# A change to a kernel

A Trainium2 kernel in Tile. Each change is traced through the code before it is run; then its result is given, and at the end why.

## The inputs

From the reference program:

~~~python
D_MODEL = 1024
BATCH = 1
SEQ = 1024
DEPTH = 1
A_HEADS = D_MODEL // 128
A_HEAD_DIM = 64
A_WIDTH = A_HEADS * A_HEAD_DIM
A_PATTERNS = ((128, 1), (512, 4), (2048, 16))
BLK = 128
NEG = -1e30
B_HEADS = D_MODEL // 256
B_EXPAND = 128
B_HEAD_V = 128
B_WIDTH_K = B_HEADS * B_EXPAND
B_WIDTH = B_HEADS * B_HEAD_V
B_CHUNK = 64
FFN_HIDDEN = ((8 * D_MODEL // 3 + 255) // 256) * 256
PLE_DIM = 256
EPS = 1e-6
IN_SIZES = (A_WIDTH, A_WIDTH, A_WIDTH,
            B_WIDTH_K, B_WIDTH_K, B_WIDTH, B_WIDTH,
            D_MODEL, D_MODEL)
IN_TOTAL = sum(IN_SIZES)
IN_SPLITS = [int(s) for s in np.cumsum(IN_SIZES)[:-1]]
kernel_name = "hybrid_dilated_attn_hgrn2_gated_merge"
_first_inputs = setup_inputs
_narrow_inputs = setup_inputs
_drawn_inputs = setup_inputs
def setup_inputs(seed: int = 0) -> dict:
    key = jax.random.key(seed)
    ks = jax.random.split(key, 20)
    nrm = lambda k, shape, fan_in: jax.random.normal(k, shape, jnp.float32) * (fan_in ** -0.5)
    gain = lambda k, shape: 1.0 + 0.01 * jax.random.normal(k, shape, jnp.float32)
    return {
        "x": jax.random.normal(ks[0], (BATCH, SEQ, D_MODEL), jnp.float32),
        "p": jax.random.normal(ks[1], (DEPTH, BATCH, SEQ, PLE_DIM), jnp.float32),
        "norm_mix": gain(ks[2], (DEPTH, D_MODEL)),
        "w_in": nrm(ks[3], (DEPTH, D_MODEL, IN_TOTAL), D_MODEL),
        "hg_lb": 0.1 * jax.random.normal(ks[4], (DEPTH + 1, B_WIDTH_K), jnp.float32),
        "hg_norm": gain(ks[5], (DEPTH, B_HEAD_V)),
        "w_a_up": nrm(ks[6], (DEPTH, A_WIDTH, D_MODEL), A_WIDTH),
        "w_b_up": nrm(ks[7], (DEPTH, B_WIDTH, D_MODEL), B_WIDTH),
        "w_out": nrm(ks[8], (DEPTH, D_MODEL, D_MODEL), D_MODEL),
        "norm_ffn": gain(ks[9], (DEPTH, D_MODEL)),
        "w_gu": nrm(ks[10], (DEPTH, D_MODEL, 2 * FFN_HIDDEN), D_MODEL),
        "w_down": nrm(ks[11], (DEPTH, FFN_HIDDEN, D_MODEL), FFN_HIDDEN),
        "norm_ple": gain(ks[12], (DEPTH, D_MODEL)),
        "w_pe": nrm(ks[13], (DEPTH, PLE_DIM, D_MODEL), PLE_DIM),
        "w_pg": nrm(ks[14], (DEPTH, D_MODEL, D_MODEL), D_MODEL),
        "norm_final": gain(ks[15], (D_MODEL,)),
    }
def setup_inputs(seed=0):
    import zlib
    import numpy as np
    out = dict(_first_inputs(seed))
    spreads = {}
    factors = {}
    for name, (base, spread) in spreads.items():
        noise = np.random.default_rng([zlib.crc32(name.encode()), seed]).standard_normal(out[name].shape)
        drawn = base * np.exp(spread * noise) if base else spread * noise
        out[name] = __import__('jax').numpy.asarray(drawn.astype(out[name].dtype))
    for name, factor in factors.items():
        out[name] = (out[name] * factor).astype(out[name].dtype)
    return out
def setup_inputs(seed=0):
    out = dict(_narrow_inputs(seed))
    wider = {'norm_mix': 8.82, 'hg_norm': 12.0, 'norm_ffn': 9.75, 'norm_ple': 12.0, 'norm_final': 6.44}
    for name, times in wider.items():
        mean = out[name].mean()
        out[name] = (mean + times * (out[name] - mean)).astype(out[name].dtype)
    return out
def setup_inputs(seed=0):
    import zlib
    import numpy as np
    out = dict(_drawn_inputs(seed))
    spreads = {}
    factors = {'norm_ple': 3.035}
    for name, (base, spread) in spreads.items():
        noise = np.random.default_rng([zlib.crc32(name.encode()), seed]).standard_normal(out[name].shape)
        drawn = base * np.exp(spread * noise) if base else spread * noise
        out[name] = __import__('jax').numpy.asarray(drawn.astype(out[name].dtype))
    for name, factor in factors.items():
        out[name] = (out[name] * factor).astype(out[name].dtype)
    return out
~~~

## The kernel

This version passes the check below. Parts that the changes do not touch are left out, as marked.

~~~python
import math
from collections import deque
from contextlib import ExitStack
import numpy as np
import concourse.bass as bass
import concourse.tile as tile
from concourse import mybir
from concourse._compat import with_exitstack
F32 = mybir.dt.float32
F32R = mybir.dt.float32r
U8 = mybir.dt.uint8
AF = mybir.ActivationFunctionType
ALU = mybir.AluOpType
PSUM = bass.MemoryType.PSUM
DRAM = bass.MemoryType.DRAM
P = 128
S = 1024
D = 1024
KD = D // P
NTOK = S // P
AW = 512
NPAIR = 4
HB = 4
FH = 2816
NF = FH // P
GROUPS = (8, 7, 7)
WARM = 12
FILL_A, SCALE_A = (2, 2, 2, 0), (1.2, 1.2, 1.2, 1.2)
FILL_B, SCALE_B = (2, 0, 2, 8), (2.5, 2.5, 2.5, 2.5)
EPS = 1e-6
LEVELS = (64, 32, 16, 8, 4, 2, 1)
V_MIX, V_FFN, V_PLE, V_FIN, V_LB0, V_LB1, V_HGN = 0, 8, 16, 24, 32, 36, 40
NVEC = 41
class Ring:
    count = 0
    def __init__(self, pool, tags):
        self.pool, self.tags, self.n = pool, list(tags), 0
    def next(self, shape, dtype, name):
        tag = self.tags[self.n % len(self.tags)]
        self.n += 1
        Ring.count += 1
        return self.pool.tile(list(shape), dtype, tag=tag, name=f"{name}_{Ring.count}")
class Filler:
    def __init__(self):
        self.queue, self.credit = deque(), 0.0
    def add(self, gen):
        self.queue.append(gen)
        return gen
    def step(self):
        gen = self.queue[0]
        try:
            return next(gen)
        except StopIteration:
            self.queue.popleft()
            return 0.0
    def run(self, us):
        self.credit += us
        while self.queue and self.credit > 0:
            self.credit -= self.step()
        if not self.queue:
            self.credit = 0.0
    def finish(self, gen=None):
        while self.queue if gen is None else gen in self.queue:
            self.step()
    def along(self, chain, scale):
        for us in chain:
            self.run(us * scale)
def drain(gen):
    for _ in gen:
        pass
@with_exitstack
def block_kernel(ctx: ExitStack, tc: tile.TileContext, a: dict, out: bass.AP):
    nc = tc.nc
    pe, dve, act, pool = nc.tensor, nc.vector, nc.scalar, nc.gpsimd
    cp = ctx.enter_context(tc.tile_pool(name="cp", bufs=1))
    sm = ctx.enter_context(tc.tile_pool(name="sm", bufs=8))
    sb = ctx.enter_context(tc.tile_pool(name="sb", bufs=1))
    ps = ctx.enter_context(tc.tile_pool(name="ps", bufs=1, space=PSUM))
    dr = ctx.enter_context(tc.tile_pool(name="dr", bufs=1, space=DRAM))
    def ring(ids):
        return Ring(sb, [f"s{i}" for i in ids])
    def half_ring(ids):
        return Ring(sb, [f"h{i}" for i in ids])
    def pring(*tags):
        return Ring(ps, tags)
    ident = cp.tile([P, P], F32, name="ident")
    ones = cp.tile([P, P], F32, name="ones")
    lmask = cp.tile([P, len(LEVELS), P // 2], U8, name="lmask")
    vec = cp.tile([P, NVEC], F32, name="vec")
    eps = cp.tile([P, 1], F32, name="eps")
    dve.memset(ones, 1.0)
    dve.memset(eps, EPS)
    def f32(t):
        return t.bitcast(F32)
    RAW, HI, LO = ring(range(0, 3)), ring(range(3, 6)), ring(range(6, 9))
    def weight(src, shape, hi_ring=None, lo_ring=None):
        raw = RAW.next(shape, F32, "wr")
        nc.sync.dma_start(raw, src)
        hi = (hi_ring or HI).next(shape, F32R, "wh")
        lo = (lo_ring or LO).next(shape, F32R, "wl")
        pool.tensor_scalar(hi, raw, 1.0, 0.0, ALU.mult, ALU.add)
        dve.tensor_sub(lo, raw, f32(hi))
        return hi, lo
    def weight_parts(src, shape):
        raw, hi, lo = RAW.next(shape, F32, "wr"), HI.next(shape, F32R, "wh"), LO.next(shape, F32R, "wl")
        def part(j):
            ks = slice(4 * j, 4 * j + 4)
            nc.sync.dma_start(raw[:, ks], src[:, ks])
            pool.tensor_scalar(hi[:, ks], raw[:, ks], 1.0, 0.0, ALU.mult, ALU.add)
            dve.tensor_sub(lo[:, ks], raw[:, ks], f32(hi)[:, ks])
        return (hi, lo), part
    def gemm_steps(dst, w, x, c0, n, ks):
        hi, lo = w
        for k in ks:
            xh, xl = x[k]
            pe.matmul(dst, hi[:, k, :], xh[:, c0 : c0 + n], start=(k == ks[0]), stop=False)
            pe.matmul(dst, hi[:, k, :], xl[:, c0 : c0 + n], start=False, stop=False)
            pe.matmul(dst, lo[:, k, :], xh[:, c0 : c0 + n], start=False, stop=(k == ks[-1]))
            yield 3 * 0.214 * n / 512
    def gemm(*args):
        drain(gemm_steps(*args))
    def newton(y, acc, tmp):
        dve.tensor_mul(tmp, y, y)
        dve.scalar_tensor_tensor(tmp, tmp, -0.5, acc, op0=ALU.mult, op1=ALU.mult)
        dve.scalar_tensor_tensor(y, tmp, 1.5, y, op0=ALU.add, op1=ALU.mult)
    def rstd_rep(dst, sq, bank, inv, t1, t2, first=True):
        pe.matmul(bank, ones, sq, start=first, stop=True)
        act.activation(dst, bank, AF.Abs_reciprocal_sqrt, bias=eps, scale=inv)
        act.activation(t1, bank, AF.Identity, bias=eps, scale=inv)
        newton(dst, t1, t2)
    def split_gain(src, gcol, hi, lo):
        act.activation(hi, src, AF.Identity, scale=vec[:, gcol : gcol + 1])
        dve.scalar_tensor_tensor(lo, src, vec[:, gcol : gcol + 1], f32(hi), op0=ALU.mult, op1=ALU.subtract)
    H = ring(range(9, 25))
    SQ = ring([48])
    MS = pring("pt0", "pt1")
    TMP = ring([37, 38])
    w_q0, part_q = weight_parts(a["w_in"][0], [P, KD, P])
    w_k0, part_k = weight_parts(a["w_in"][1], [P, KD, P])
    XR, SQT = ring(range(25, 33)), ring(range(33, 37))
    halves = [slice(0, 512), slice(512, 1024)]
    xg = []
    sqs = SQ.next([P, S], F32, "sqs")
    nc.scalar.dma_start(vec, a["vec"])
    scratch = cp.tile([P, 1], F32, name="scratch")
    act.activation(scratch, eps, AF.Square)
    warm = MS.next([P, 512], F32, "warm")
    for _ in range(WARM):
        pe.matmul(warm[:, :P], ones, ones, start=True, stop=True)
    for k in range(KD):
        xr = XR.next([P, S], F32, "xr")
        h, l = H.next([P, S], F32R, "xh"), H.next([P, S], F32R, "xl")
        for c, cs in enumerate(halves if k == 0 else [slice(0, S)]):
            nc.sync.dma_start(xr[:, cs], a["xT"][k][:, cs])
            if k == 0 and c == 0:
                part_q(0)
            split_gain(xr[:, cs], V_MIX + k, h[:, cs], l[:, cs])
        xg.append((h, l))
        if k in (0, 1, 2):
            (lambda: part_k(0), lambda: part_q(1), lambda: part_k(1))[k]()
        if k == 0:
            act.activation(sqs, xr, AF.Square)
        else:
            sq = SQT.next([P, S], F32, "sq")
            act.activation(sq, xr, AF.Square)
            (pool if k % 2 else dve).tensor_add(sqs, sqs, sq)
    nc.sync.dma_start(ident, a["ident"])
    lm = ring([45]).next([P, len(LEVELS), P // 2], F32, "lm")
    nc.sync.dma_start(lm, a["lmask"])
    dve.tensor_copy(lmask, lm)
    NB = ring([47]).next([P, S], F32, "nb")
    nc.sync.dma_start(NB, a["nb"])
    RS = ring([46])
    rs = RS.next([P, S], F32, "rs")
    t1, t2 = TMP.next([P, S], F32, "t"), TMP.next([P, S], F32, "t")
    for c in range(2):
        cs = slice(c * 512, c * 512 + 512)
# ... lines 178 to 181 left out
    rn = cp.tile([P, NTOK], F32, name="rn")
    rna = cp.tile([P, NTOK], F32, name="rna")
    rnb = cp.tile([P, NTOK], F32, name="rnb")
# ... lines 185 to 187 left out
    MM = pring("b0", "b1", "b2", "sp", "ov")
    QK, VR, PR, PT = ring(range(25, 37)), ring(range(37, 41)), ring(range(41, 45)), ring([45, 48])
    EV, OT = half_ring([0, 1, 2]), half_ring([3])
    ya_dram = dr.tile([NPAIR, P, S], F32, name="ya_dram")
    yb_dram = dr.tile([HB, P, S], F32, name="yb_dram")
    sg_dram = dr.tile([16, P, S], F32, name="sg_dram")
    def proj_chunk(dst, w, c, scale=None):
        cs = slice(c * 512, c * 512 + 512)
        b = MM.next([P, 512], F32, "mm")
        yield from gemm_steps(b, w, xg, c * 512, 512, range(KD))
        if scale is None:
            dve.tensor_mul(dst, b, rs[:, cs])
        else:
            dve.scalar_tensor_tensor(dst, b, scale, rs[:, cs], op0=ALU.mult, op1=ALU.mult)
    def qk_gemm(p, res, wq=None, wk=None):
        halves = [(slice(64 * h, 64 * h + 64), slice(64 - 64 * h, 128 - 64 * h)) for h in range(2)]
        wq = wq or weight(a["w_in"][2 * p], [P, KD, P])
# ... lines 205 to 224 left out
    def nat_gemm(b, wts, t):
        ts_ = slice(t * P, (t + 1) * P)
        for k in range(KD):
            hi, lo = wts[k // 4]
            xh, xl = xg[k]
            pe.matmul(b, xh[:, ts_], hi[:, k % 4, :], start=(k == 0), stop=False)
            pe.matmul(b, xh[:, ts_], lo[:, k % 4, :], start=False, stop=False)
            pe.matmul(b, xl[:, ts_], hi[:, k % 4, :], start=False, stop=(k == KD - 1))
            yield 3 * 0.107
# ... lines 234 to 247 left out
    def gate_gemm(j):
        w = weight(a["w_in"][20 + j], [P, KD, P])
        for c in range(2):
            ev = EV.next([P, 512], F32, "gt")
            yield from proj_chunk(ev, w, c)
            nc.sync.dma_start(sg_dram[(j % 2) * 8 + j // 2][:, c * 512 : c * 512 + 512], ev)
    SEG = {1: (256,), 2: (256,), 3: (384,), 4: (512,), 5: (512, 256), 6: (512, 256), 7: (512, 384), 8: (512, 512)}
    def attend(p, h, qk, vs):
# ... lines 256 to 258 left out
        for g in range(2):
            rows = []
            for i in range(4 * g, 4 * g + 4):
                n = (i + 1) * P
                sp = ps.tile([P, S], F32, tag="sp", name=f"sp{p}{h}{i}")
# ... lines 264 to 270 left out
                m = sm.tile([P, 1], F32, tag="m", name="m")
                den = sm.tile([P, 1], F32, tag="den", name="den")
                rd = sm.tile([P, 1], F32, tag="rd", name="rd")
# ... lines 274 to 283 left out
            ov = ps.tile([P, 512], F32, tag="ov", name=f"ov{p}{h}{g}")
            nj = 4 * g + 4
            def pv(j, c0, pth):
                lv = vs[j // 2][:, j % 2, hh].rearrange("p a d -> p (a d)")
                pe.matmul(ov[:, c0:], lv, pth[:, 0, c0:], start=(j == 0), stop=False)
                pe.matmul(ov[:, c0:], lv, pth[:, 1, c0:], start=False, stop=(j == nj - 1))
            behind = None
            for j in range(nj):
                i0 = max(0, j - 4 * g)
                pt = ps.tile([P, 512], F32, tag=f"pt{j % 2}", name=f"pt{p}{h}{g}{j}")
# ... lines 294 to 309 left out
    HP = pring("sp", "pt0", "pt1", "ov")
    VN = ring(range(25, 29))
    FR, QR, GR, KR = ring([29, 30]), ring([31, 32]), ring([33, 34]), ring([35, 47])
    ER, AR = ring([38, 39, 40]), ring([41])
    QE, KE, KN, ST = ring([42]), ring([43]), ring([44]), ring([45])
    N1, N2, N3 = ring([48]), ring([36]), ring([37])
    lb, oml = cp.tile([P, HB], F32, name="lb"), cp.tile([P, HB], F32, name="oml")
    e0, e1 = cp.tile([P, HB], F32, name="e0"), cp.tile([P, HB], F32, name="e1")
# ... lines 318 to 327 left out
    def ib_gemm(half, vn):
        wts = [weight(a["w_ib"][half, j], [P, 4, 256]) for j in range(2)]
        vn += [VN.next([P, 4, 256], F32, "vn") for _ in range(2)]
        for t in range(NTOK):
            b = MM.next([P, 512], F32, "mm")[:, :256]
            yield from nat_gemm(b, wts, t)
            act.activation(vn[t // 4][:, t % 4, :], b, AF.Identity, scale=rn[:, t : t + 1])
# ... lines 335 to 357 left out
    def hg_head(hd, b, k, q, g, vn):
        v0 = (hd % 2) * P
        vch = lambda c: vn[c // 4][:, c % 4, v0 : v0 + P]
        b3 = b.rearrange("p (n t) -> p n t", n=NTOK)
        A = AR.next([P, NTOK, P], F32, "A")
# ... lines 363 to 372 left out
        def halves_of_blocks(hl):
            view = lambda t: t.rearrange("p (n two h) -> p n two h", two=2, h=hl)
            e = ER.next([P, S], F32, "e")
            ev, bv, kv, qv = view(e), view(b), view(k), view(q)
            ref = bv[:, :, 0, hl - 1 : hl].to_broadcast([P, S // (2 * hl), hl])
            dve.tensor_sub(ev[:, :, 0, :], ref, bv[:, :, 0, :])
            pool.tensor_sub(ev[:, :, 1, :], bv[:, :, 1, :], ref)
            act.activation(e, e, AF.Exp)
            dve.tensor_mul(ev[:, :, 0, :], ev[:, :, 0, :], kv[:, :, 0, :])
            pool.tensor_mul(ev[:, :, 1, :], ev[:, :, 1, :], qv[:, :, 1, :])
            return e
        ahead = [halves_of_blocks(hl) for hl in LEVELS[:2]]
        for l, hl in enumerate(LEVELS):
            e = ahead.pop(0)
            if l + 2 < len(LEVELS):
                ahead.append(halves_of_blocks(LEVELS[l + 2]))
            gp = HP.next([P, 512], F32, "g")
            right = e.rearrange("p (c n two h) -> p c n two h", c=NTOK, two=2, h=hl)[:, :, :, 1, :]
            for c in range(NTOK):
                pe.matmul(gp[:, c * 64 : c * 64 + 64], e[:, c * P : (c + 1) * P], right[:, c], start=True, stop=True)
            dve.copy_predicated(
                A.rearrange("p c (n two h) -> p c n two h", two=2, h=hl)[:, :, :, 1, :],
# ... lines 395 to 398 left out
        eb = sm.tile([P, NTOK], F32, tag="eb", name="eb")
        act.activation(eb, b3[:, :, P - 1], AF.Exp)
        ke = KE.next([P, S], F32, "ke")
        ke3 = ke.rearrange("p (n t) -> p n t", n=NTOK)
        pool.tensor_sub(ke3, b3[:, :, P - 1 : P].to_broadcast([P, NTOK, P]), b3)
        act.activation(ke, ke, AF.Exp)
        pool.tensor_mul(ke, ke, k)
# ... lines 406 to 411 left out
        for c in range(2):
            n = 4 if c == 0 else 3
            tp = HP.next([P, 512], F32, "g")
            for j in range(n):
                cs = slice((4 * c + j) * P, (4 * c + j + 1) * P)
                pe.transpose(tp[:, j * P : (j + 1) * P], ke[:, cs], ident)
            act.copy(kn[:, c * 512 : c * 512 + n * P], tp[:, : n * P])
            yield 1.0
        for c in range(2):
            n = 4 if c == 0 else 3
            dp = HP.next([P, 512], F32, "g")
            for j in range(n):
                ch = 4 * c + j
                cs = slice(ch * P, (ch + 1) * P)
                pe.matmul(dp[:, j * P : (j + 1) * P], kn[:, cs], vch(ch), start=True, stop=True)
                if ch == 0:
                    dve.tensor_copy(st[:, 1, :], dp[:, :P])
                else:
                    dve.scalar_tensor_tensor(
                        st[:, ch + 1, :], st[:, ch, :], eb[:, ch : ch + 1], dp[:, j * P : (j + 1) * P],
# ... lines 432 to 436 left out
        for c in range(2):
            op = HP.next([P, 512], F32, "g")
            for j in range(4):
                ch = 4 * c + j
                cs = slice(ch * P, (ch + 1) * P)
                pe.matmul(op[:, j * P : (j + 1) * P], vch(ch), A[:, ch, :], start=True, stop=(ch == 0))
                if ch:
                    pe.matmul(op[:, j * P : (j + 1) * P], st[:, ch, :], qe[:, cs], start=False, stop=True)
            cs = slice(c * 512, c * 512 + 512)
            act.activation(t1[:, cs], op, AF.Square)
# ... lines 447 to 451 left out
            )
        nc.sync.dma_start(yb_dram[hd], g)
    fill = Filler()
    gates = iter(range(16))
    def add_gates(n):
        for _, j in zip(range(n), gates):
            fill.add(gate_gemm(j))
    qk, vs = [], []
    drain(qk_gemm(0, qk, w_q0, w_k0))
    MM = pring("b0", "b1", "b2")
    drain(v_gemm(0, vs))
    for p in range(NPAIR):
        qk_next, vs_next, need = [], vs, None
        if p + 1 < NPAIR:
            need = fill.add(qk_gemm(p + 1, qk_next))
        else:
            hg0 = {}
            need = fill.add(hg_proj(0, hg0))
# ... lines 470 to 478 left out
    for hd in range(HB):
        hg_next, need = {}, None
        if hd + 1 < HB:
            need = fill.add(hg_proj(hd + 1, hg_next))
# ... lines 483 to 488 left out
    MM = pring("b0", "b1", "b2", "sp", "pt0", "pt1", "ov")
    def mm():
        return MM.next([P, 512], F32, "mm")
    def split(src, hr, lr):
        h, l = hr.next([P, S], F32R, "h"), lr.next([P, S], F32R, "l")
        act.copy(h, src)
        dve.tensor_sub(l, src, f32(h))
        return h, l
    YH, YW, SG = ring(range(25, 41)), ring([41, 42, 43, 44]), ring([45, 46, 47, 48])
    yx = []
    for j in range(8):
        yr = YW.next([P, S], F32, "yr")
        nc.sync.dma_start(yr, ya_dram[j] if j < 4 else yb_dram[j - 4])
        yx.append(split(yr, YH, YH))
    MH = ring(range(9, 25))
    mx = []
    for d in range(KD):
        w = weight(a["w_up"][d], [P, KD, P])
        sa, sb_ = SG.next([P, S], F32, "sa"), SG.next([P, S], F32, "sb")
        nc.sync.dma_start(sa, sg_dram[d])
        nc.sync.dma_start(sb_, sg_dram[8 + d])
        act.activation(sa, sa, AF.Sigmoid)
        act.activation(sb_, sb_, AF.Sigmoid)
        for c in range(2):
            cs = slice(c * 512, c * 512 + 512)
            for sg, k0 in ((sa, 0), (sb_, 4)):
                b = mm()
                gemm(b, w, yx, c * 512, 512, range(k0, k0 + 4))
                dve.tensor_mul(sg[:, cs], b, sg[:, cs])
        pool.tensor_add(sa, sa, sb_)
        mx.append(split(sa, MH, MH))
    x1_dram = dr.tile([KD, P, S], F32, name="x1_dram")
    act_dram = dr.tile([NF, P, S], F32, name="act_dram")
    def pair(r, name):
        return [r.next([P, 512], F32, name) for _ in range(2)]
    def square(d, c, x, sums, sq_ring, eng):
        if d == 0:
            act.activation(sums[c], x, AF.Square)
        else:
            sq = sq_ring.next([P, 512], F32, "sq")
            act.activation(sq, x, AF.Square)
            eng.tensor_add(sums[c], sums[c], sq)
    def token_scale(rs, sums, tmps):
        for c in range(2):
            rstd_rep(rs[c], sums[c], mm(), 1.0 / D, tmps[0], tmps[1])
    def block(slots, src):
        t = slots.next([P, 2, 512], F32R, "B")
        act.copy(t[:, 0], src)
        dve.tensor_sub(t[:, 1], src, f32(t)[:, 0])
        return t
    SUMS, RS2 = half_ring([0, 1]), half_ring([2, 3])
    XS, XG = ring([25, 26]), ring(range(27, 35))
    R11, RT1, R21 = ring(range(35, 39)), ring(range(39, 43)), ring(range(43, 47))
    RT2, RT3, RT4, R22 = (ring(range(9 + 4 * j, 13 + 4 * j)) for j in range(4))
    TT = ring([47, 48])
    sums = pair(SUMS, "sums")
    c0, c1 = halves
    xs, B11, T1, B21 = [], [], [], []
    for d in range(KD):
        x = XS.next([P, S], F32, "x1")
        nc.sync.dma_start(x, a["xT"][d])
        w = weight(a["w_out"][d], [P, KD, P])
        for cs in halves:
            b = mm()
            gemm(b, w, mx, cs.start, 512, range(KD))
            dve.tensor_add(x[:, cs], b, x[:, cs])
        nc.sync.dma_start(x1_dram[d], x)
        g = XG.next([P, S], F32, "xg")
        xs.append(g)
        for c, cs in enumerate(halves):
            act.activation(g[:, cs], x[:, cs], AF.Identity, scale=vec[:, V_FFN + d : V_FFN + d + 1])
        if d < 4:
            B11.append(block(R11, g[:, c0]))
            t = TT.next([P, 512], F32, "tt")
            pool.tensor_sub(t, g[:, c1], g[:, c0])
            T1.append(block(RT1, t))
        else:
            B21.append(block(R21, g[:, c0]))
        for c, cs in enumerate(halves):
            square(d, c, x[:, cs], sums, RS2, pool)
    T2, T3, T4, B22 = [], [], [], []
    TT = ring([25, 26])
    for j in range(4):
        t = TT.next([P, 2, 512], F32, "tt")
        lo_, hi_ = xs[j], xs[4 + j]
        dve.tensor_sub(t[:, 0], hi_[:, c1], lo_[:, c1])
        T3.append(block(RT3, t[:, 0]))
        pool.tensor_add(t[:, 1], t[:, 0], lo_[:, c0])
        T2.append(block(RT2, t[:, 1]))
        dve.tensor_sub(t[:, 0], hi_[:, c0], t[:, 1])
        T4.append(block(RT4, t[:, 0]))
        B22.append(block(R22, hi_[:, c1]))
    QU, SF = ring([3, 4, 5, 6, 7, 8, 25, 26]), ring([47, 48])
    T = ring(range(27, 35))
    UB = (pring("b0", "b1", "b2", "ov"), pring("pt0", "pt1", "sp"))
    rs = None
    def quarter(src):
        q = QU.next([P, 2, 4, P], F32R, "q")
        act.copy(q[:, 0], src)
        dve.tensor_sub(q[:, 1], src, f32(q)[:, 0])
        return q
    def product(dst, q, right, more=False):
        for k in range(4):
            bh, bl = right[k][:, 0], right[k][:, 1]
            pe.matmul(dst, q[:, 0, k], bh, start=not more and k == 0, stop=False, skip_group_check=more)
            pe.matmul(dst, q[:, 0, k], bl, start=False, stop=False, skip_group_check=more)
            pe.matmul(dst, q[:, 1, k], bh, start=False, stop=k == 3, skip_group_check=more)
    def half_tile(name):
        return T.next([P, 512], F32, name)
    for ft in range(NF):
        w0, w1 = RAW.next([P, KD, P], F32, "wg"), RAW.next([P, KD, P], F32, "wu")
        nc.sync.dma_start(w0, a["w_gu"][2 * ft])
        nc.sync.dma_start(w1, a["w_gu"][2 * ft + 1])
        a11, a12, a21, a22 = w0[:, :4], w0[:, 4:], w1[:, :4], w1[:, 4:]
        s12, s34 = SF.next([P, 2, 4, P], F32, "s12"), SF.next([P, 2, 4, P], F32, "s34")
        pool.tensor_add(s12[:, 0], a21, a22)
        pool.tensor_sub(s12[:, 1], s12[:, 0], a11)
        pool.tensor_sub(s34[:, 0], a11, a21)
        pool.tensor_sub(s34[:, 1], a12, s12[:, 1])
        if ft % 2 == 0:
            b1, b2, b3, b4 = (UB[0].next([P, 512], F32, "u") for _ in range(4))
        else:
            b1, b2 = (UB[1].next([P, 512], F32, "u") for _ in range(2))
            b34 = UB[1].next([P, 2, 512], F32, "u")
            b3, b4 = b34[:, 0], b34[:, 1]
        product(b1, quarter(a11), B11)
        product(b4, quarter(s12[:, 0]), T1)
        m1 = half_tile("m1")
        act.copy(m1, b1)
        product(b1, quarter(a12), B21, True)
        product(b2, quarter(s12[:, 1]), T2)
        u2, u3 = half_tile("u2"), half_tile("u3")
        dve.tensor_add(u2, b2, m1)
        product(b3, quarter(s34[:, 0]), T3)
        if rs is None:
            rs = pair(RS2, "rs")
            token_scale(rs, sums, [half_tile("t") for _ in range(2)])
        gs, us = T.next([P, S], F32, "gs"), T.next([P, S], F32, "us")
        dve.tensor_mul(gs[:, c0], b1, rs[0])
        act.activation(gs[:, c0], gs[:, c0], AF.Silu)
        dve.tensor_add(u3, b3, u2)
        dve.tensor_add(us[:, c1], b4, u3)
        product(b3, quarter(a22), T4, True)
        product(b4, quarter(s34[:, 1]), B22, True)
        dve.tensor_add(us[:, c0], b3, u2)
        dve.tensor_add(gs[:, c1], b4, u2)
        pool.tensor_mul(us[:, c1], us[:, c1], rs[1])
        pool.tensor_mul(gs[:, c1], gs[:, c1], rs[1])
        act.activation(gs[:, c1], gs[:, c1], AF.Silu)
        pool.tensor_mul(us[:, c0], us[:, c0], rs[0])
        dve.tensor_mul(us[:, c0], us[:, c0], gs[:, c0])
        dve.tensor_mul(us[:, c1], us[:, c1], gs[:, c1])
        nc.sync.dma_start(act_dram[ft], us)
    ACS = list(range(35, 47)) + list(range(9, 25))
    AC, AR, XA = ring(ACS), ring([27, 28, 29, 30]), ring([31, 32, 33, 34, 25, 26, 47, 48])
    X3 = ring(ACS[16:] + ACS[:2] + [29, 30])
    SQ = ring([27, 28])
    xa, x3 = [], []
    def load_act(ft):
        r = AR.next([P, S], F32, "ar")
        nc.sync.dma_start(r, act_dram[ft])
        return split(r, AC, AC)
    f0 = 0
    for gi, G in enumerate(GROUPS):
        ac = [load_act(ft) for ft in range(f0, f0 + G)]
        f0 += G
        last = f0 == NF
        if last:
            sums = pair(SUMS, "sums")
        for d in range(KD):
            if gi == 0:
                x = XA.next([P, S], F32, "xa")
                nc.sync.dma_start(x, x1_dram[d])
                xa.append(x)
            w = weight(a[f"w_dn{gi}"][d], [P, G, P])
            for cs in halves:
                b = mm()
                gemm(b, w, ac, cs.start, 512, range(G))
                dve.tensor_add(xa[d][:, cs], b, xa[d][:, cs])
            if last:
                h, l = X3.next([P, S], F32R, "xh"), X3.next([P, S], F32R, "xl")
                for c, cs in enumerate(halves):
                    split_gain(xa[d][:, cs], V_PLE + d, h[:, cs], l[:, cs])
                    square(d, c, xa[d][:, cs], sums, SQ, pool)
                x3.append((h, l))
    L = ACS[2:16]
    PX, PW = ring(L[0:4]), ring(L[4:8])
    WH, WL = ring([3, 4, 5, L[8]]), ring([6, 7, 8, L[9]])
    RF, T4 = ring(L[10:12]), ring([27, 28] + L[12:14])
    px = []
    for k in range(2):
        pr = RAW.next([P, S], F32, "pr")
        nc.sync.dma_start(pr, a["pT"][k])
        px.append(split(pr, PX, PX))
    wpe = [weight(a["w_pe"][j], [P, 2, 512], PW, PW) for j in range(2)]
    rs = None
    sumf, rf = RF.next([P, S], F32, "sumf"), RF.next([P, S], F32, "rf")
    def ple(d, w, c0, n):
        nonlocal rs
        cs = slice(c0, c0 + n)
        b = mm()[:, :n]
        gemm(b, w, x3, c0, n, range(KD))
        if rs is None:
            rs = pair(RS2, "rs3")
            token_scale(rs, sums, [T4.next([P, 512], F32, "t") for _ in range(2)])
        hi, lo = wpe[d // 4]
        o = (d % 4) * P
        b2 = mm()[:, :n]
        gemm(b2, (hi[:, :, o : o + P], lo[:, :, o : o + P]), px, c0, n, range(2))
        t = T4.next([P, 512], F32, "t")[:, :n]
        dve.tensor_mul(t, b, rs[c0 // 512][:, c0 % 512 : c0 % 512 + n])
        act.activation(t, t, AF.Sigmoid)
        dve.tensor_mul(t, b2, t)
        x = xa[d][:, cs]
        dve.tensor_add(x, x, t)
        if d == 0:
            act.activation(sumf[:, cs], x, AF.Square)
        else:
            act.activation(t, x, AF.Square)
            if d < KD - 1:
                pool.tensor_add(sumf[:, cs], sumf[:, cs], t)
        act.activation(x, x, AF.Identity, scale=vec[:, V_FIN + d : V_FIN + d + 1])
        return t
    OS = ring(ACS[16:18])
    later = []
    def finish(c0, n, t, last):
        cs = slice(c0, c0 + n)
        t1, t2 = (T4.next([P, 512], F32, "t")[:, :n] for _ in range(2))
        b = mm()[:, :n]
        pe.matmul(b, ones, sumf[:, cs], start=True, stop=False)
        rstd_rep(rf[:, cs], t, b, 1.0 / D, t1, t2, first=False)
        if last:
            for j in range(2):
                o = OS.next([P, 4, n], F32, "o")
                for d in range(4):
                    (pool if d == 3 else dve).tensor_mul(o[:, d, :], xa[4 * j + d][:, cs], rf[:, cs])
                nc.sync.dma_start(out[4 * j : 4 * j + 4, :, cs].rearrange("d p t -> p d t"), o)
            return
        def scaled(d):
            x = xa[d][:, cs]
            (pool if d % 2 else dve).tensor_mul(x, x, rf[:, cs])
            nc.sync.dma_start(out[d][:, cs], x)
        later.extend((scaled, d) for d in range(KD))
    for d in range(4):
        w = weight(a["w_pg"][d], [P, KD, P], WH, WL)
        for cs in halves:
            ple(d, w, cs.start, 512)
    wpg = [weight(a["w_pg"][d], [P, KD, P], WH, WL) for d in range(4, KD)]
    T4 = ring([27, 28] + L[12:14] + [L[4], L[5], 0, 1, 2])
    for c0, n in ((0, 512), (512, 256), (768, 256)):
        for d in range(4, KD):
            t = ple(d, wpg[d - 4], c0, n)
            for f, j in later[:2]:
                f(j)
            del later[:2]
        finish(c0, n, t, c0 == 768)
def _consts():
    r = np.arange(P)[:, None]
    col = np.arange(S)[None, :]
    off = (NTOK - 1 - col // P) * P + r - col % P
    m = ((off >= 0) & (off <= 128)).astype(np.int64)
    m += (off >= 0) & (off <= 512) & (off % 4 == 0)
    m += (off >= 0) & (off <= 2048) & (off % 16 == 0)
    nb = np.where(m > 0, -np.log(np.maximum(m, 1)), 1e30).astype(np.float32)
    s = np.arange(P)[:, None]
    lm = []
    for h in LEVELS:
        right = np.arange(P).reshape(-1, 2, h)[:, 1].reshape(1, -1)
        lm.append((s // (2 * h) == right // (2 * h)) & (s % (2 * h) < h))
    lm = np.stack(lm, 1)
    return nb, lm.astype(np.float32), np.eye(P, dtype=np.float32)
def _tiles(w):
    k, n = w.shape
    return np.ascontiguousarray(w.reshape(k // P, P, n // P, P).transpose(2, 1, 0, 3))
def _strips(w):
    return np.ascontiguousarray(w.reshape(2, 4, P, 2, 256).transpose(3, 0, 2, 1, 4))
def _layout(i):
    i = {k: np.asarray(v) for k, v in i.items()}
# ... lines 767 to 769 left out
    order += [j for h in range(HB) for j in (16 + h, 24 + h, 12 + h)]
    order += [j for d in range(KD) for j in (28 + d, 36 + d)]
    gu = _tiles(i["w_gu"][0]).reshape(2, NF, P, KD, P).transpose(1, 0, 2, 3, 4).reshape(2 * NF, P, KD, P)
    cols = lambda v: v.reshape(-1, P).T
    nb, lm, ident = _consts()
    r = {
        "xT": i["x"][0].T.reshape(KD, P, S),
        "pT": i["p"][0, 0].T.reshape(2, P, S),
        "vec": np.concatenate(
# ... lines 779 to 785 left out
        "w_out": _tiles(i["w_out"][0]),
        "w_gu": gu,
        "w_pe": i["w_pe"][0].reshape(2, P, 2, 512).transpose(2, 1, 0, 3),
        "w_pg": _tiles(i["w_pg"][0]),
    }
    f0 = 0
    for gi, G in enumerate(GROUPS):
        r[f"w_dn{gi}"] = _tiles(i["w_down"][0][f0 * P : (f0 + G) * P])
        f0 += G
    return {k: np.ascontiguousarray(v) for k, v in r.items()}
def kernel(**inputs):
    import concourse.bacc as bacc
    from concourse.bass_utils import run_bass_kernel_spmd
    nc = bacc.Bacc("TRN2", target_bir_lowering=False, num_devices=1)
    arrays = _layout(inputs)
    args = {
        k: nc.dram_tensor(k, v.shape, mybir.dt.from_np(v.dtype), kind="ExternalInput").ap() for k, v in arrays.items()
    }
    o = nc.dram_tensor("outT", (KD, P, S), F32, kind="ExternalOutput").ap()
    with tile.TileContext(nc) as tc:
        block_kernel(tc, args, o)
    r = run_bass_kernel_spmd(nc, [arrays], core_ids=[0])
    y = np.asarray(r.results[0]["outT"]).reshape(D, S)
    return np.ascontiguousarray(y.T).reshape(1, S, D)
~~~

## The check

Each version is built for the chip and then run in the instruction-level simulator with its race detector on. The run must end, and the outputs must be finite and agree with the reference within bounds. A version can fail by a data race, a semaphore race, a deadlock, NaN or inf, wrong values, a read of memory that it has not written, or a refusal by the build. The simulator fills memory that was never written with NaN and refuses most reads of bytes that still belong to an earlier tile. Tile gives a tile its slot at its first write; tiles of one tag take their slots in the order in which the code first writes them, while other ready work may be reordered; a deadlock over slots is found when the kernel is built.

## Change 1, to the kernel above

~~~diff
--- before.py
+++ after.py
@@ -23,7 +23,8 @@
 HB = 4
 FH = 2816
 NF = FH // P
-GROUPS = (8, 7, 7)
+GROUPS = (4, 6, 6, 6)
+KORDER = (0, 4, 1, 5, 2, 6, 3, 7)
 WARM = 12
 FILL_A, SCALE_A = (2, 2, 2, 0), (1.2, 1.2, 1.2, 1.2)
 FILL_B, SCALE_B = (2, 0, 2, 8), (2.5, 2.5, 2.5, 2.5)
@@ -531,19 +532,37 @@
     def token_scale(rs, sums, tmps):
         for c in range(2):
             rstd_rep(rs[c], sums[c], mm(), 1.0 / D, tmps[0], tmps[1])
+    c0, c1 = halves
     def block(slots, src):
         t = slots.next([P, 2, 512], F32R, "B")
         act.copy(t[:, 0], src)
         dve.tensor_sub(t[:, 1], src, f32(t)[:, 0])
         return t
+    def right_b11(f, i, n, slots):
+        return block(slots, f[i][:, c0])
+    def right_t1(f, i, n, slots):
+        dve.tensor_sub(f[i][:, c0], f[i][:, c1], f[i][:, c0])
+        return block(slots, f[i][:, c0])
+    def right_t3(f, i, n, slots):
+        pool.tensor_sub(f[i][:, c1], f[i + n][:, c1], f[i][:, c1])
+        return block(slots, f[i][:, c1])
+    def right_b21(f, i, n, slots):
+        return block(slots, f[i + n][:, c0])
+    def right_b22(f, i, n, slots):
+        return block(slots, f[i + n][:, c1])
+    def right_t4(f, i, n, slots):
+        pool.tensor_sub(f[i + n][:, c1], f[i + n][:, c1], f[i][:, c0])
+        dve.tensor_sub(f[i + n][:, c0], f[i + n][:, c0], f[i + n][:, c1])
+        return block(slots, f[i + n][:, c0])
+    def right_t2(f, i, n, slots):
+        return block(slots, f[i + n][:, c1])
+    RIGHT = (right_b11, right_t1, right_t3, right_b21, right_b22, right_t4, right_t2)
+    RS = [list(range(35 + 4 * j, 39 + 4 * j)) for j in range(3)] + [list(range(9 + 4 * j, 13 + 4 * j)) for j in range(4)]
     SUMS, RS2 = half_ring([0, 1]), half_ring([2, 3])
     XS, XG = ring([25, 26]), ring(range(27, 35))
-    R11, RT1, R21 = ring(range(35, 39)), ring(range(39, 43)), ring(range(43, 47))
-    RT2, RT3, RT4, R22 = (ring(range(9 + 4 * j, 13 + 4 * j)) for j in range(4))
-    TT = ring([47, 48])
+    SLOTS = [ring(r) for r in RS]
     sums = pair(SUMS, "sums")
-    c0, c1 = halves
-    xs, B11, T1, B21 = [], [], [], []
+    xs, right = [], [[] for _ in RIGHT]
     for d in range(KD):
         x = XS.next([P, S], F32, "x1")
         nc.sync.dma_start(x, a["xT"][d])
@@ -557,124 +576,140 @@
         xs.append(g)
         for c, cs in enumerate(halves):
             act.activation(g[:, cs], x[:, cs], AF.Identity, scale=vec[:, V_FFN + d : V_FFN + d + 1])
-        if d < 4:
-            B11.append(block(R11, g[:, c0]))
-            t = TT.next([P, 512], F32, "tt")
-            pool.tensor_sub(t, g[:, c1], g[:, c0])
-            T1.append(block(RT1, t))
-        else:
-            B21.append(block(R21, g[:, c0]))
+        for j in (0, 1) if d < 4 else (2,):
+            right[j].append(RIGHT[j](xs, d % 4, 4, SLOTS[j]))
         for c, cs in enumerate(halves):
             square(d, c, x[:, cs], sums, RS2, pool)
-    T2, T3, T4, B22 = [], [], [], []
-    TT = ring([25, 26])
-    for j in range(4):
-        t = TT.next([P, 2, 512], F32, "tt")
-        lo_, hi_ = xs[j], xs[4 + j]
-        dve.tensor_sub(t[:, 0], hi_[:, c1], lo_[:, c1])
-        T3.append(block(RT3, t[:, 0]))
-        pool.tensor_add(t[:, 1], t[:, 0], lo_[:, c0])
-        T2.append(block(RT2, t[:, 1]))
-        dve.tensor_sub(t[:, 0], hi_[:, c0], t[:, 1])
-        T4.append(block(RT4, t[:, 0]))
-        B22.append(block(R22, hi_[:, c1]))
-    QU, SF = ring([3, 4, 5, 6, 7, 8, 25, 26]), ring([47, 48])
-    T = ring(range(27, 35))
+    for j in range(3, 7):
+        right[j] = [RIGHT[j](xs, i, 4, SLOTS[j]) for i in range(4)]
+    QU, SF, T = ring(range(3, 9)), ring([47, 48]), ring(range(29, 35))
     UB = (pring("b0", "b1", "b2", "ov"), pring("pt0", "pt1", "sp"))
-    rs = None
-    def quarter(src):
-        q = QU.next([P, 2, 4, P], F32R, "q")
+    units = 0
+    def product(dst, src, n, right, more=False):
+        q = QU.next([P, 2, n, P], F32R, "q")
         act.copy(q[:, 0], src)
         dve.tensor_sub(q[:, 1], src, f32(q)[:, 0])
-        return q
-    def product(dst, q, right, more=False):
-        for k in range(4):
+        for k in range(n):
             bh, bl = right[k][:, 0], right[k][:, 1]
             pe.matmul(dst, q[:, 0, k], bh, start=not more and k == 0, stop=False, skip_group_check=more)
             pe.matmul(dst, q[:, 0, k], bl, start=False, stop=False, skip_group_check=more)
-            pe.matmul(dst, q[:, 1, k], bh, start=False, stop=k == 3, skip_group_check=more)
-    def half_tile(name):
-        return T.next([P, 512], F32, name)
-    for ft in range(NF):
-        w0, w1 = RAW.next([P, KD, P], F32, "wg"), RAW.next([P, KD, P], F32, "wu")
-        nc.sync.dma_start(w0, a["w_gu"][2 * ft])
-        nc.sync.dma_start(w1, a["w_gu"][2 * ft + 1])
-        a11, a12, a21, a22 = w0[:, :4], w0[:, 4:], w1[:, :4], w1[:, 4:]
-        s12, s34 = SF.next([P, 2, 4, P], F32, "s12"), SF.next([P, 2, 4, P], F32, "s34")
-        pool.tensor_add(s12[:, 0], a21, a22)
-        pool.tensor_sub(s12[:, 1], s12[:, 0], a11)
-        pool.tensor_sub(s34[:, 0], a11, a21)
-        pool.tensor_sub(s34[:, 1], a12, s12[:, 1])
-        if ft % 2 == 0:
+            pe.matmul(dst, q[:, 1, k], bh, start=False, stop=k == n - 1, skip_group_check=more)
+    def unit(src0, src1, n, right, after=lambda j: None):
+        nonlocal units
+        w0, w1 = RAW.next([P, 2 * n, P], F32, "w0"), RAW.next([P, 2 * n, P], F32, "w1")
+        nc.sync.dma_start(w0, src0)
+        nc.sync.dma_start(w1, src1)
+        a11, a12, a21, a22 = w0[:, :n], w0[:, n:], w1[:, :n], w1[:, n:]
+        s12, s34 = SF.next([P, 2, n, P], F32, "s12"), SF.next([P, 2, n, P], F32, "s34")
+        s1, s2, s3, s4 = s12[:, 0], s12[:, 1], s34[:, 0], s34[:, 1]
+        pool.tensor_add(s1, a21, a22)
+        pool.tensor_sub(s3, a11, a21)
+        pool.tensor_sub(s2, s1, a11)
+        pool.tensor_sub(s4, a12, s2)
+        if units % 2 == 0:
             b1, b2, b3, b4 = (UB[0].next([P, 512], F32, "u") for _ in range(4))
         else:
             b1, b2 = (UB[1].next([P, 512], F32, "u") for _ in range(2))
             b34 = UB[1].next([P, 2, 512], F32, "u")
             b3, b4 = b34[:, 0], b34[:, 1]
-        product(b1, quarter(a11), B11)
-        product(b4, quarter(s12[:, 0]), T1)
-        m1 = half_tile("m1")
+        units += 1
+        m, v = T.next([P, 2, 512], F32, "m"), T.next([P, 2, 512], F32, "v")
+        m1, m5, m7, u = m[:, 0], m[:, 1], v[:, 0], v[:, 1]
+        product(b1, a11, n, right[0])
+        after(0)
         act.copy(m1, b1)
-        product(b1, quarter(a12), B21, True)
-        product(b2, quarter(s12[:, 1]), T2)
-        u2, u3 = half_tile("u2"), half_tile("u3")
-        dve.tensor_add(u2, b2, m1)
-        product(b3, quarter(s34[:, 0]), T3)
+        product(b4, s1, n, right[1])
+        after(1)
+        act.copy(m5, b4)
+        product(b3, s3, n, right[2])
+        after(2)
+        act.copy(m7, b3)
+        pool.tensor_add(m5, m5, m7)
+        product(b1, a12, n, right[3], True)
+        after(3)
+        product(b4, s4, n, right[4], True)
+        after(4)
+        product(b3, a22, n, right[5], True)
+        after(5)
+        product(b2, s2, n, right[6])
+        after(6)
+        dve.tensor_add(u, b2, m1)
+        return b1, b4, b3, m5, u
+    AS = ring([25, 26, 27, 28])
+    staged, f_next = [], 0
+    def stage(G):
+        nonlocal staged, f_next
+        staged = []
+        for ft in range(f_next, f_next + G):
+            t = AS.next([P, S], F32, "as")
+            nc.sync.dma_start(t, act_dram[ft])
+            staged.append(t)
+        f_next += G
+    SLOTS = [ring(r[:3]) for r in RS]
+    right_next = [None] * 7
+    def produce(j):
+        n = len(staged) // 2
+        right_next[j] = [RIGHT[j](staged, i, n, SLOTS[j]) for i in range(n)]
+    rs = None
+    for ft in range(NF):
+        if ft == NF - 1:
+            stage(GROUPS[0])
+        b11, b12, b21, m57, u = unit(
+            a["w_gu"][2 * ft], a["w_gu"][2 * ft + 1], 4, right, produce if ft == NF - 1 else lambda j: None
+        )
         if rs is None:
             rs = pair(RS2, "rs")
-            token_scale(rs, sums, [half_tile("t") for _ in range(2)])
+            token_scale(rs, sums, [T.next([P, 512], F32, "t") for _ in range(2)])
         gs, us = T.next([P, S], F32, "gs"), T.next([P, S], F32, "us")
-        dve.tensor_mul(gs[:, c0], b1, rs[0])
+        dve.tensor_mul(gs[:, c0], b11, rs[0])
         act.activation(gs[:, c0], gs[:, c0], AF.Silu)
-        dve.tensor_add(u3, b3, u2)
-        dve.tensor_add(us[:, c1], b4, u3)
-        product(b3, quarter(a22), T4, True)
-        product(b4, quarter(s34[:, 1]), B22, True)
-        dve.tensor_add(us[:, c0], b3, u2)
-        dve.tensor_add(gs[:, c1], b4, u2)
-        pool.tensor_mul(us[:, c1], us[:, c1], rs[1])
+        dve.tensor_add(gs[:, c1], b12, u)
+        dve.tensor_add(us[:, c0], b21, u)
+        pool.tensor_add(us[:, c1], m57, u)
         pool.tensor_mul(gs[:, c1], gs[:, c1], rs[1])
         act.activation(gs[:, c1], gs[:, c1], AF.Silu)
         pool.tensor_mul(us[:, c0], us[:, c0], rs[0])
+        pool.tensor_mul(us[:, c1], us[:, c1], rs[1])
         dve.tensor_mul(us[:, c0], us[:, c0], gs[:, c0])
         dve.tensor_mul(us[:, c1], us[:, c1], gs[:, c1])
         nc.sync.dma_start(act_dram[ft], us)
-    ACS = list(range(35, 47)) + list(range(9, 25))
-    AC, AR, XA = ring(ACS), ring([27, 28, 29, 30]), ring([31, 32, 33, 34, 25, 26, 47, 48])
-    X3 = ring(ACS[16:] + ACS[:2] + [29, 30])
-    SQ = ring([27, 28])
-    xa, x3 = [], []
-    def load_act(ft):
-        r = AR.next([P, S], F32, "ar")
-        nc.sync.dma_start(r, act_dram[ft])
-        return split(r, AC, AC)
-    f0 = 0
+    T = ring([29, 30, 31])
+    XA = ring([RS[0][3], RS[1][3], RS[2][3], RS[3][3], RS[4][3], RS[5][3], 34, RS[6][3]])
+    X3 = ring([25, 26, 27, 28, 32, 33] + RS[0][:3] + RS[1][:3] + RS[2][:3] + RS[3][:1])
+    AS = ring([25, 26, 27, 28, 32, 33])
+    xa, x3 = {}, {}
     for gi, G in enumerate(GROUPS):
-        ac = [load_act(ft) for ft in range(f0, f0 + G)]
-        f0 += G
-        last = f0 == NF
+        right, right_next = right_next, [None] * 7
+        last = gi == len(GROUPS) - 1
         if last:
             sums = pair(SUMS, "sums")
-        for d in range(KD):
+        else:
+            stage(GROUPS[gi + 1])
+        for d in range(4):
             if gi == 0:
-                x = XA.next([P, S], F32, "xa")
-                nc.sync.dma_start(x, x1_dram[d])
-                xa.append(x)
-            w = weight(a[f"w_dn{gi}"][d], [P, G, P])
-            for cs in halves:
-                b = mm()
-                gemm(b, w, ac, cs.start, 512, range(G))
-                dve.tensor_add(xa[d][:, cs], b, xa[d][:, cs])
+                for i in (d, d + 4):
+                    xa[i] = XA.next([P, S], F32, "xa")
+                    nc.sync.dma_start(xa[i], x1_dram[i])
+            x, y = xa[d], xa[d + 4]
+            w = a[f"w_dn{gi}"]
+            b11, b12, b21, m57, u = unit(w[d], w[d + 4], G // 2, right, produce if d == 3 and not last else lambda j: None)
+            pool.tensor_add(y[:, c1], y[:, c1], m57)
+            dve.tensor_add(x[:, c0], b11, x[:, c0])
+            pool.tensor_add(x[:, c1], x[:, c1], u)
+            pool.tensor_add(y[:, c0], y[:, c0], u)
+            dve.tensor_add(x[:, c1], b12, x[:, c1])
+            dve.tensor_add(y[:, c0], b21, y[:, c0])
+            dve.tensor_add(y[:, c1], y[:, c1], u)
             if last:
-                h, l = X3.next([P, S], F32R, "xh"), X3.next([P, S], F32R, "xl")
-                for c, cs in enumerate(halves):
-                    split_gain(xa[d][:, cs], V_PLE + d, h[:, cs], l[:, cs])
-                    square(d, c, xa[d][:, cs], sums, SQ, pool)
-                x3.append((h, l))
-    L = ACS[2:16]
-    PX, PW = ring(L[0:4]), ring(L[4:8])
-    WH, WL = ring([3, 4, 5, L[8]]), ring([6, 7, 8, L[9]])
-    RF, T4 = ring(L[10:12]), ring([27, 28] + L[12:14])
+                for i in (d, d + 4):
+                    h, l = X3.next([P, S], F32R, "xh"), X3.next([P, S], F32R, "xl")
+                    for c, cs in enumerate(halves):
+                        split_gain(xa[i][:, cs], V_PLE + i, h[:, cs], l[:, cs])
+                        square(i, c, xa[i][:, cs], sums, RS2, pool)
+                    x3[i] = (h, l)
+    PX, PW = ring([9, 10, 11, 13]), ring([14, 15, 17, 18])
+    WH, WL = ring([3, 4, 5, 47]), ring([6, 7, 8, 48])
+    RF, T4 = ring([22, 23]), ring([29, 30, 31, 19])
     px = []
     for k in range(2):
         pr = RAW.next([P, S], F32, "pr")
@@ -687,7 +722,7 @@
         nonlocal rs
         cs = slice(c0, c0 + n)
         b = mm()[:, :n]
-        gemm(b, w, x3, c0, n, range(KD))
+        gemm(b, w, x3, c0, n, KORDER)
         if rs is None:
             rs = pair(RS2, "rs3")
             token_scale(rs, sums, [T4.next([P, 512], F32, "t") for _ in range(2)])
@@ -709,7 +744,7 @@
                 pool.tensor_add(sumf[:, cs], sumf[:, cs], t)
         act.activation(x, x, AF.Identity, scale=vec[:, V_FIN + d : V_FIN + d + 1])
         return t
-    OS = ring(ACS[16:18])
+    OS = ring([25, 26])
     later = []
     def finish(c0, n, t, last):
         cs = slice(c0, c0 + n)
@@ -734,7 +769,7 @@
         for cs in halves:
             ple(d, w, cs.start, 512)
     wpg = [weight(a["w_pg"][d], [P, KD, P], WH, WL) for d in range(4, KD)]
-    T4 = ring([27, 28] + L[12:14] + [L[4], L[5], 0, 1, 2])
+    T4 = ring([29, 30, 31, 19, 14, 15, 0, 1, 2])
     for c0, n in ((0, 512), (512, 256), (768, 256)):
         for d in range(4, KD):
             t = ple(d, wpg[d - 4], c0, n)
~~~

### Trace

1. Hunks in order.
   - `GROUPS` becomes (4, 6, 6, 6), and `KORDER` is new.
   - Seven `right_*` builders, `RS` and `SLOTS` (35–46, 9–24) replace R11…R22. T1…T4 are now made in place in `xs`.
   - `QU` shrinks to 3–8 and `T` to 29–34. `quarter` is folded into `product`, and the gate body becomes `unit`, with the b3/b4 products reordered.
   - `AS`, `stage` and `produce` stage `act_dram` tiles. Slot rings are `r[:3]`.
   - The down projection uses `unit` on `w_dn{gi}[d]` and `[d+4]`. `XA`, `X3`, `T` and `AS` get new lists, and `xa` and `x3` become dicts.
   - `PX`, `PW`, `WH`, `WL`, `RF`, `T4` and `OS` get literal lists. The `ple` gemm uses `KORDER`.

2. Constants and layout. 4+6+6+6 = 22 = NF. `_layout` loops over `GROUPS`, so `w_dn0`…`w_dn3` exist, and `w[d]` has shape [P, G, P]. `unit` takes [P, 2n, P] with n = G//2, so shapes agree. `KORDER` starts at 0 and ends at 7, and `start=(k == ks[0])`, `stop=(k == ks[-1])` index it directly, so each group opens and closes once.

3. Is the algebra still right? T1 = B12−B11 goes into `f[i][:, c0]` and T3 = B22−B12 into `f[i][:, c1]`. `right_t4` writes T2 = B22−T1 into `f[i+n][:, c1]`, then B21−T2 into `f[i+n][:, c0]`; `right_t2` reads T2. B21 and B22 are blocked before being overwritten (j = 3, 4 precede 5). In `unit`, b1 = M1+M2, b4 = M5+M3, b3 = M7+a22·(B21−T2), u = M6+M1, m57 = M5+M7. The outputs b11, b12+u, b21+u and m57+u are the four Winograd results. The down loop adds the same four to x and y.

4. Engine legality. `pool.tensor_add(m5, m5, m7)`, `pool.tensor_add(us[:, c1], m57, u)` and `pool.tensor_add(x[:, c1], x[:, c1], u)` touch only tiles of `T` or `xa`, all SBUF. GpSimd cannot access PSUM by the Trainium skill's PSUM page; b11, b12 and b21 are read by `dve` or `act` only. The m1, m5 and m7 copies precede the accumulating products on the same bank in code, so tile tracking orders them.

5. PSUM slots in the gate loop: can `token_scale` at ft = 0 block? `mm()` was called 32 times for w_up and 16 for w_out, so indices 48 and 49 give "ov" and "b0". Unit 0 holds b0, b1, b2 and ov. The "ov" tile waits for b12, read by `dve.tensor_add(gs[:, c1], b12, u)`, which needs no `rs`. The "b0" tile waits for b11, read with `rs[0]`, already produced through "ov". No cycle; the chain is finite.

6. Handover of `right`. At ft = 21 `stage(4)` fills 25–28. `produce(j)` runs after product j, the last reader of `right[j]`, and writes r0, r1. Group 0 at d = 3 produces three tiles into r2, r0, r1, again after product j. Middle group 1 repeats this with r2, r0, r1. Group 3 produces nothing. `f_next` runs 4, 10, 16, 22, so `act_dram` stays in range. `xa` takes the fourth slots 38, 42, 46, 12, 16, 20, 24 and slot 34, outside every `r[:3]`.

7. T in the down loop: slots 29, 30, 31 with two tiles a unit. Unit 0 holds 29, 30; unit 1 holds 31, 29; unit 2 holds 30, 31. Unit 0 waits on the gate loop's last uses of 29 and 30 (`gs` and `us` of ft = 20), and each later unit on an earlier unit's additions; these need nothing later.

8. X3 during the last group. Its list is [25, 26, 27, 28, 32, 33] + [35, 36, 37] + [39, 40, 41] + [43, 44, 45] + [9], 16 tiles for 8 pairs. Fills: i = 0: 25, 26; i = 4: 27, 28; i = 1: 32, 33; i = 5: 35, 36; i = 2: 37, 39; i = 6: 40, 41; i = 3: 43, 44; i = 7: 45 and 9. Slot 35 at d = 1 still holds `right[0]`, read by units d = 2 and 3. Those units need no x3 tile (their inputs are RAW, QU, SF, T, UB), so the write is delayed rather than circular, since other ready work may go ahead.

9. Who holds slot 9 afterwards? `x3[7]`'s low part. It is read by `gemm(b, w, x3, c0, n, KORDER)` in every `ple`, the final one (d = 7, columns 768–1023) included, so slot 9 is released only after that matmul.

10. The next tile of slot 9: `PX, PW = ring([9, 10, 11, 13]), ring([14, 15, 17, 18])`. `px.append(split(pr, PX, PX))` for k = 0 takes `h` in 9 and `l` in 10; k = 1 takes 11 and 13. So `px[0]`'s high part has to wait for `x3[7]`'s low part. In the earlier version X3 was 13–24, 35, 36, 29, 30 and PX was 37–40, with no slot shared.

11. Could all the `x3` gemms run before `px` is needed, closing the wait? `MM` continues at index 50. `ple(0, …, 0)`: b in "b1", `token_scale` in "b2" and "sp", b2 in "pt0". `ple(0, …, 512)`: "pt1", "ov". `ple(1, …)`: "b0", "b1", then "b2", "sp". `ple(2, …, 0)` asks for "pt0" for b. That tag's previous tile is the first b2, whose `gemm(b2, …, px, …)` needs `px[0]`. Tiles of one tag are first written in code order, so this b cannot start before that b2 finishes. Hence the x3 gemms of d = 2…7 never run.

12. The cycle is therefore closed: `px[0]` high waits for slot 9; slot 9 waits for the last x3 gemm; that gemm waits through "pt0" for the first b2; the first b2 waits for `px[0]` high. No reordering breaks it, as each edge is a data dependence or a slot order.

13. Remaining lists. WH 3, 4, 5, 47 and WL 6, 7, 8, 48 reuse finished QU and SF slots. PW 14, 15, 17, 18, RF 22, 23 and T4 29, 30, 31, 19 meet neither X3 nor XA. OS 25, 26 reuses `x3[0]`, but `finish(…, last)` is the only user and comes after every gemm. The omitted lines of `attend`, `hg_head`, `_layout` and others are not touched by these lists.

14. Weighing: arithmetic, engine rules and the right/T/PSUM handovers hold. The one fault is slot 9, in both X3 and PX while both tiles must be live together, and it is certain on every schedule. Slot allocation waits rather than overwriting, so the forecast is a slot deadlock, found when the kernel is built, rather than a stale read or wrong values.

Verdict before the run: it deadlocks (chance of passing: 3 in 100).

### Result

The version deadlocked.

~~~text
DeadlockException: Deadlock detected!
Tile wr_1723_12554 (needed by I-12555, InstDMACopy from kernel.py::99) is waiting for a slot of tag 's1' of pool 'sb' (bufs=1); all of that tag's slots are held by pr_1714_12536.
Tile h_1715_12538 (needed by I-12540, InstTensorCopy from kernel.py::495) is waiting for a slot of tag 's9' of pool 'sb' (bufs=1); all of that tag's slots are held by xl_1711_12525.
Tile wh_1780_12942 (needed by I-12944, InstTensorScalarPtr from kernel.py::102) is waiting for a slot of tag 's47' of pool 'sb' (bufs=1); all of that tag's slots are held by wh_1762_12838.
If the tiles on a line above must be live at the same time, raise bufs= for their tag or give some of them another tag.
  line 840, in kernel: with tile.TileContext(nc) as tc:
~~~

## Trying a fix

Step 12 of the trace found this cycle: h_1715 is the high part of px[0], waiting for 's9' behind xl_1711, the low part of x3[7]. The waits on 's1' (pr_1714) and 's47' (wh_1762) follow from it. PX needs a fourth slot outside X3; slot 21 is idle.

~~~diff
--- before.py
+++ after.py
@@ -708,5 +708,5 @@
                         square(i, c, xa[i][:, cs], sums, RS2, pool)
                     x3[i] = (h, l)
-    PX, PW = ring([9, 10, 11, 13]), ring([14, 15, 17, 18])
+    PX, PW = ring([10, 11, 13, 21]), ring([14, 15, 17, 18])
     WH, WL = ring([3, 4, 5, 47]), ring([6, 7, 8, 48])
     RF, T4 = ring([22, 23]), ring([29, 30, 31, 19])
~~~

PX becomes 10, 11, 13, 21, disjoint from X3, XA, PW, WH, WL, RF and both T4 lists. Slot 21 was last used by right_t2 blocks, read by the last group's units, which do not need px. No space is added. The remaining risk is a fault the deadlock hid: a race between staged tiles, or error from the subtractive products now also used in the down projection. Chance of passing: 88 in 100.

The patched version passed the check.

The run confirms that moving `PX` off slot 9 lets the build finish, and that nothing hidden behind the deadlock fails the check; the patched version was not run on a chip. The patch cures the fault for the check and keeps the whole change. The low part of `px[1]` now waits for the last unit's `right[6]` to leave slot 21, which needs no later tile. No other printed list needs mending.

## Why change 1 failed

The deciding rule comes from the code and the message: a tag of `sb`, with `bufs=1`, has one slot, and its tile holds it until the last reader. A later tile on that tag must not feed work that the last reader waits for. Before the change `X3` used 13 to 24, 35, 36, 29 and 30 and `PX` used 37 to 40, so the two shared no slot.

On a chip. The build stops while the instructions are being ordered, so no program exists and nothing reaches a chip.

The trace in hindsight. The forecast of a slot deadlock was right. Steps 9 to 11 decided it: the shared slot, its last reader, and the link through "pt0". The unfreed `wh_1762` agrees with the gemms of d = 2 to 7 not running. The recount agrees: `mm()` index 50 gives "b1", 53 and 60 both give "pt0", and `X3` has 16 tiles. The report names no tag among 35 to 45, so step 8's delayed writes did not stop the build. The message does not print the "pt0" link; that edge comes from the code. The patched version passed with only the `PX` list altered, so the check found no second fault.

To carry over. When slot lists of a `bufs=1` pool are rewritten by hand, intersect the lists of tiles that must be live together, here `X3` and `PX`. For each shared slot, check whether the earlier tile's last reader can run before the later tile's first write, PSUM ring reuse included.
